# Regrouping the expert up-projection weight stream from eight pieces to four larger ones, with matching column dealing in the gather and new slot helpers

A Trainium2 kernel in raw Bass, reviewed for correctness before it was run.

## The reference

~~~python
import numpy as np
import jax, jax.numpy as jnp
from jax import lax
D_MODEL = 1024
BATCH = 1
SEQ = 256
DEPTH = 1
DEC_BATCH = 8
DEC_SEQ = 8
PAST_LEN = 2048
PAGE_SIZE = 128
MIX_WIDTH = D_MODEL
RET_WIDTH = MIX_WIDTH // 2
RET_HEADS = 4
RET_HEAD_DIM = RET_WIDTH // RET_HEADS
MLSTM_WIDTH = MIX_WIDTH - RET_WIDTH
MLSTM_HEADS = 4
MLSTM_HEAD_DIM = MLSTM_WIDTH // MLSTM_HEADS
CONV_WIDTH = 4
CHUNK = 128
ROPE_BASE = 10000.0
N_EXPERTS = 32
TOP_K = 4
D_FF = D_MODEL
SWIGLU_LIMIT = 7.0
SWIGLU_ALPHA = 1.702
EXPERT_BLOCK = 128
N_MOD = 6
EPS = 1e-6
PROJ_SIZES = (RET_WIDTH, RET_WIDTH, RET_WIDTH, RET_WIDTH, 2 * MLSTM_WIDTH, MLSTM_WIDTH, MLSTM_WIDTH, MLSTM_HEADS, MLSTM_HEADS)
PROJ_COLS = sum(PROJ_SIZES)
kernel_name = 'hybrid_retention_mlstm_moe_step'
def rms_norm(x, g):
    xf = x.astype(jnp.float32)
    y = xf * lax.rsqrt(jnp.mean(xf * xf, axis=-1, keepdims=True) + EPS)
    return (y * g.astype(jnp.float32)).astype(x.dtype)
def head_norm(x, g):
    mu = jnp.mean(x, axis=-1, keepdims=True)
    xc = x - mu
    var = jnp.mean(xc * xc, axis=-1, keepdims=True)
    return xc * lax.rsqrt(var + EPS) * g.astype(jnp.float32)
def rotary(x, pos):
    half = x.shape[-1] // 2
    inv_freq = jnp.power(ROPE_BASE, -jnp.arange(half, dtype=jnp.float32) / half)
    ang = pos.astype(jnp.float32)[:, None] * inv_freq[None, :]
    cos = jnp.cos(ang)[None, :, None, :]
    sin = jnp.sin(ang)[None, :, None, :]
    x1, x2 = x[..., :half], x[..., half:]
    return jnp.concatenate([x1 * cos - x2 * sin, x2 * cos + x1 * sin], axis=-1)
def to_chunks(x, L):
    B, T, H = x.shape[:3]
    x = x.reshape((B, T // L, L, H) + x.shape[3:])
    return jnp.moveaxis(x, (1, 2), (0, 3))
def from_chunks(x):
    x = jnp.moveaxis(x, (0, 3), (1, 2))
    B, NC, L, H = x.shape[:4]
    return x.reshape((B, NC * L, H) + x.shape[4:])
def retention(q, k, v, S0, log_gamma):
    T = q.shape[1]
    L = min(CHUNK, T)
    idx = jnp.arange(L, dtype=jnp.float32)
    rel = idx[:, None] - idx[None, :]
    decay = jnp.where(rel >= 0, jnp.exp(log_gamma[:, None, None] * jnp.maximum(rel, 0.0)), 0.0)
    q_decay = jnp.exp(log_gamma[:, None] * (idx + 1.0))[..., None]
    k_decay = jnp.exp(log_gamma[:, None] * (L - 1.0 - idx))[..., None]
    chunk_decay = jnp.exp(log_gamma * L)[:, None, None]
    def step(S, inp):
        qc, kc, vc = inp
        scores = jnp.einsum('bhid,bhjd->bhij', qc, kc) * decay
        out = jnp.einsum('bhij,bhje->bhie', scores, vc) + jnp.einsum('bhid,bhde->bhie', qc * q_decay, S)
        S = chunk_decay * S + jnp.einsum('bhjd,bhje->bhde', kc * k_decay, vc)
        return S, out
    S, out = lax.scan(step, S0, (to_chunks(q, L), to_chunks(k, L), to_chunks(v, L)))
    return S, from_chunks(out)
def mlstm(q, k, v, i_pre, log_f, C0, n0, m0):
    T = q.shape[1]
    L = min(CHUNK, T)
    causal = jnp.tril(jnp.ones((L, L), dtype=bool))
    def step(carry, inp):
        C, n, m = carry
        qc, kc, vc, ic, fc = inp
        b = jnp.cumsum(fc, axis=-1)
        d_log = jnp.where(causal, b[..., :, None] - b[..., None, :] + ic[..., None, :], -jnp.inf)
        inter_log = b + m[..., None]
        m_t = jnp.maximum(inter_log, jnp.max(d_log, axis=-1))
        w_intra = jnp.exp(d_log - m_t[..., None])
        w_inter = jnp.exp(inter_log - m_t)
        s = jnp.einsum('bhid,bhjd->bhij', qc, kc) * w_intra
        num = jnp.einsum('bhij,bhje->bhie', s, vc) + w_inter[..., None] * jnp.einsum('bhid,bhde->bhie', qc, C)
        den = jnp.sum(s, axis=-1) + w_inter * jnp.einsum('bhid,bhd->bhi', qc, n)
        h = num / jnp.maximum(jnp.abs(den), jnp.exp(-m_t))[..., None]
        b_last = b[..., -1]
        w_log = b_last[..., None] - b + ic
        m_new = jnp.maximum(b_last + m, jnp.max(w_log, axis=-1))
        w_k = jnp.exp(w_log - m_new[..., None])[..., None] * kc
        carry_decay = jnp.exp(b_last + m - m_new)
        C = carry_decay[..., None, None] * C + jnp.einsum('bhjd,bhje->bhde', w_k, vc)
        n = carry_decay[..., None] * n + jnp.sum(w_k, axis=2)
        return (C, n, m_new), h
    inputs = (to_chunks(q, L), to_chunks(k, L), to_chunks(v, L), to_chunks(i_pre, L), to_chunks(log_f, L))
    (C, n, m), h = lax.scan(step, (C0, n0, m0), inputs)
    return C, n, m, from_chunks(h)
def causal_conv(x, buf, w, b):
    T = x.shape[1]
    xp = jnp.concatenate([buf.astype(x.dtype), x], axis=1)
    y = b
    for j in range(CONV_WIDTH):
        y = y + w[j] * xp[:, j:j + T]
    return jax.nn.silu(y), xp[:, xp.shape[1] - (CONV_WIDTH - 1):]
def moe(x, w_router, b_router, w_up, b_up, w_down, b_down):
    T, D = x.shape
    logits = (x @ w_router + b_router).astype(jnp.float32)
    top_vals, top_idx = lax.top_k(logits, TOP_K)
    gates = jax.nn.softmax(top_vals, axis=-1)
    flat_e = top_idx.reshape(-1)
    order = jnp.argsort(flat_e)
    sorted_e = flat_e[order]
    tok = order // TOP_K
    counts = jnp.bincount(flat_e, length=N_EXPERTS)
    padded = (counts + EXPERT_BLOCK - 1) // EXPERT_BLOCK * EXPERT_BLOCK
    pad_end = jnp.cumsum(padded)
    pad_start = pad_end - padded
    start = jnp.cumsum(counts) - counts
    dest = pad_start[sorted_e] + (jnp.arange(T * TOP_K) - start[sorted_e])
    n_blocks = -(-(T * TOP_K) // EXPERT_BLOCK) + N_EXPERTS
    cap = n_blocks * EXPERT_BLOCK
    slot_tok = jnp.full((cap,), T, dtype=jnp.int32).at[dest].set(tok.astype(jnp.int32))
    block_e = jnp.minimum(jnp.searchsorted(pad_end, jnp.arange(n_blocks) * EXPERT_BLOCK, side='right'), N_EXPERTS - 1)
    x_pad = jnp.concatenate([x, jnp.zeros((1, D), x.dtype)], axis=0)
    xb = x_pad[slot_tok].reshape(n_blocks, EXPERT_BLOCK, D)
    def expert(args):
        xe, e = args
        hu = xe @ w_up[e] + b_up[e]
        gate = jnp.minimum(hu[:, :D_FF], SWIGLU_LIMIT)
        lin = jnp.clip(hu[:, D_FF:], -SWIGLU_LIMIT, SWIGLU_LIMIT)
        glu = gate * jax.nn.sigmoid(SWIGLU_ALPHA * gate)
        return ((lin + 1.0) * glu) @ w_down[e] + b_down[e]
    yb = lax.map(expert, (xb, block_e))
    y_sorted = yb.reshape(cap, D)[dest]
    weights = gates.reshape(-1)[order]
    out = jax.ops.segment_sum(y_sorted.astype(jnp.float32) * weights[:, None], tok, num_segments=T)
    return out.astype(x.dtype)
def layer(x, pos, c, S_ret, C, n, m, conv_buf, w_mod, b_mod, g_mix, g_ffn, w_in, b_igate, b_fgate, w_conv, b_conv, g_ret, g_mlstm, w_out, w_router, b_router, w_up, b_up, w_down, b_down):
    B, T, D = x.shape
    f32 = jnp.float32
    mod = (jax.nn.silu(c) @ w_mod + b_mod)[:, None, :]
    sh_a, sc_a, gt_a, sh_f, sc_f, gt_f = jnp.split(mod, N_MOD, axis=-1)
    h = rms_norm(x, g_mix) * (1.0 + sc_a) + sh_a
    p = h @ w_in
    cuts = [int(s) for s in np.cumsum(PROJ_SIZES)[:-1]]
    rq, rk, rv, rg, mqk, mv, mo, mi, mf = jnp.split(p, cuts, axis=-1)
    def heads(t, H):
        return t.astype(f32).reshape(B, T, H, -1)
    log_gamma = jnp.log1p(-jnp.exp2(-5.0 - jnp.arange(RET_HEADS, dtype=f32)))
    q_r = rotary(heads(rq, RET_HEADS), pos)
    k_r = rotary(heads(rk, RET_HEADS), pos) * RET_HEAD_DIM ** -0.5
    S_new, y_r = retention(q_r, k_r, heads(rv, RET_HEADS), S_ret.astype(f32), log_gamma)
    y_r = jax.nn.silu(rg.astype(f32)) * head_norm(y_r, g_ret).reshape(B, T, RET_WIDTH)
    qk, conv_new = causal_conv(mqk, conv_buf, w_conv, b_conv)
    mq, mk = jnp.split(qk, 2, axis=-1)
    i_pre = mi.astype(f32) + b_igate.astype(f32)
    log_f = jax.nn.log_sigmoid(mf.astype(f32) + b_fgate.astype(f32))
    C_new, n_new, m_new, y_m = mlstm(heads(mq, MLSTM_HEADS), heads(mk, MLSTM_HEADS) * MLSTM_HEAD_DIM ** -0.5, heads(mv, MLSTM_HEADS), i_pre, log_f, C.astype(f32), n.astype(f32), m.astype(f32))
    y_m = jax.nn.sigmoid(mo.astype(f32)) * head_norm(y_m, g_mlstm).reshape(B, T, MLSTM_WIDTH)
    mixed = jnp.concatenate([y_r, y_m], axis=-1).astype(x.dtype) @ w_out
    x = x + gt_a * mixed
    h2 = rms_norm(x, g_ffn) * (1.0 + sc_f) + sh_f
    x = x + gt_f * moe(h2.reshape(B * T, D), w_router, b_router, w_up, b_up, w_down, b_down).reshape(B, T, D)
    return x, S_new, C_new, n_new, m_new, conv_new
def setup_inputs(seed: int = 0) -> dict:
    key = jax.random.key(seed)
    ks = iter(jax.random.split(key, 32))
    f32 = jnp.float32
    def nrm(shape, scale):
        return jax.random.normal(next(ks), shape, f32) * scale
    return {
        'x_prompt': nrm((BATCH, SEQ, D_MODEL), 1.0),
        'x_sample': nrm((DEC_BATCH, DEC_SEQ, D_MODEL), 1.0),
        'c_prompt': nrm((BATCH, D_MODEL), 1.0),
        'c_sample': nrm((DEC_BATCH, D_MODEL), 1.0),
        'state_ret': nrm((DEPTH, DEC_BATCH, RET_HEADS, RET_HEAD_DIM, RET_HEAD_DIM), 0.5),
        'state_mlstm_c': nrm((DEPTH, DEC_BATCH, MLSTM_HEADS, MLSTM_HEAD_DIM, MLSTM_HEAD_DIM), 0.5),
        'state_mlstm_n': nrm((DEPTH, DEC_BATCH, MLSTM_HEADS, MLSTM_HEAD_DIM), 0.5),
        'state_mlstm_m': nrm((DEPTH, DEC_BATCH, MLSTM_HEADS), 1.0),
        'state_conv': nrm((DEPTH, DEC_BATCH, CONV_WIDTH - 1, 2 * MLSTM_WIDTH), 1.0),
        'w_mod': nrm((DEPTH, D_MODEL, N_MOD * D_MODEL), 0.5 * D_MODEL ** -0.5),
        'b_mod': nrm((DEPTH, N_MOD * D_MODEL), 0.02),
        'g_mix': 1.0 + nrm((DEPTH, D_MODEL), 0.02),
        'g_ffn': 1.0 + nrm((DEPTH, D_MODEL), 0.02),
        'w_in': nrm((DEPTH, D_MODEL, PROJ_COLS), D_MODEL ** -0.5),
        'b_igate': nrm((DEPTH, MLSTM_HEADS), 0.1),
        'b_fgate': jnp.linspace(3.0, 6.0, MLSTM_HEADS, dtype=f32)[None, :] + nrm((DEPTH, MLSTM_HEADS), 0.1),
        'w_conv': nrm((DEPTH, CONV_WIDTH, 2 * MLSTM_WIDTH), CONV_WIDTH ** -0.5),
        'b_conv': nrm((DEPTH, 2 * MLSTM_WIDTH), 0.02),
        'g_ret': 1.0 + nrm((DEPTH, RET_HEADS, RET_HEAD_DIM), 0.02),
        'g_mlstm': 1.0 + nrm((DEPTH, MLSTM_HEADS, MLSTM_HEAD_DIM), 0.02),
        'w_out': nrm((DEPTH, MIX_WIDTH, D_MODEL), MIX_WIDTH ** -0.5),
        'w_router': nrm((DEPTH, D_MODEL, N_EXPERTS), D_MODEL ** -0.5),
        'b_router': nrm((DEPTH, N_EXPERTS), 0.01),
        'w_up': nrm((DEPTH, N_EXPERTS, D_MODEL, 2 * D_FF), D_MODEL ** -0.5),
        'b_up': nrm((DEPTH, N_EXPERTS, 2 * D_FF), 0.02),
        'w_down': nrm((DEPTH, N_EXPERTS, D_FF, D_MODEL), D_FF ** -0.5),
        'b_down': nrm((DEPTH, N_EXPERTS, D_MODEL), 0.02),
        'g_final': 1.0 + nrm((D_MODEL,), 0.02),
    }
def reference(x_prompt, x_sample, c_prompt, c_sample, state_ret, state_mlstm_c, state_mlstm_n, state_mlstm_m, state_conv, w_mod, b_mod, g_mix, g_ffn, w_in, b_igate, b_fgate, w_conv, b_conv, g_ret, g_mlstm, w_out, w_router, b_router, w_up, b_up, w_down, b_down, g_final):
    f32 = jnp.float32
    bp, tp = x_prompt.shape[0], x_prompt.shape[1]
    ts = x_sample.shape[1]
    pos_p = jnp.arange(tp, dtype=jnp.int32)
    pos_s = PAST_LEN + jnp.arange(ts, dtype=jnp.int32)
    zero_ret = jnp.zeros((bp, RET_HEADS, RET_HEAD_DIM, RET_HEAD_DIM), f32)
    zero_c = jnp.zeros((bp, MLSTM_HEADS, MLSTM_HEAD_DIM, MLSTM_HEAD_DIM), f32)
    zero_n = jnp.zeros((bp, MLSTM_HEADS, MLSTM_HEAD_DIM), f32)
    zero_m = jnp.zeros((bp, MLSTM_HEADS), f32)
    zero_conv = jnp.zeros((bp, CONV_WIDTH - 1, 2 * MLSTM_WIDTH), x_prompt.dtype)
    xp, xs = x_prompt, x_sample
    new_p, new_s = [], []
    for l in range(DEPTH):
        lp = (w_mod[l], b_mod[l], g_mix[l], g_ffn[l], w_in[l], b_igate[l], b_fgate[l], w_conv[l], b_conv[l], g_ret[l], g_mlstm[l], w_out[l], w_router[l], b_router[l], w_up[l], b_up[l], w_down[l], b_down[l])
        xp, *st_p = layer(xp, pos_p, c_prompt, zero_ret, zero_c, zero_n, zero_m, zero_conv, *lp)
        xs, *st_s = layer(xs, pos_s, c_sample, state_ret[l], state_mlstm_c[l], state_mlstm_n[l], state_mlstm_m[l], state_conv[l], *lp)
        new_p.append(st_p)
        new_s.append(st_s)
    def stack(states, i):
        return jnp.stack([s[i] for s in states], axis=0)
    y_prompt = rms_norm(xp, g_final)
    y_sample = rms_norm(xs, g_final)
    return (y_prompt, y_sample, stack(new_p, 0), stack(new_p, 1), stack(new_p, 2), stack(new_p, 3), stack(new_p, 4), stack(new_s, 0), stack(new_s, 1), stack(new_s, 2), stack(new_s, 3), stack(new_s, 4))
_drawn_inputs = setup_inputs
def setup_inputs(seed=0):
    import zlib
    import numpy as np
    out = dict(_drawn_inputs(seed))
    spreads = {}
    factors = {'g_ffn': 3.414,
     'g_ret': 7.69,
     'g_mlstm': 8.0,
     'b_router': 5.831,
     'b_up': 8.0,
     'b_down': 33.583,
     'g_final': 9.349}
    for name, (base, spread) in spreads.items():
        noise = np.random.default_rng([zlib.crc32(name.encode()), seed]).standard_normal(out[name].shape)
        drawn = base * np.exp(spread * noise) if base else spread * noise
        out[name] = __import__('jax').numpy.asarray(drawn.astype(out[name].dtype))
    for name, factor in factors.items():
        out[name] = (out[name] * factor).astype(out[name].dtype)
    return out
~~~

## The kernel before

This version passed the check below.

Parts that the change does not touch are left out, as marked.

~~~python
import numpy as np
import concourse.bass as bass
from concourse import mybir
from contextlib import ExitStack
D = 1024
KD = D // 128
SEQ, NSEQ, TS = 256, 8, 8
NTOK = SEQ + NSEQ * TS
NT = 3
ROWS = [128, 128, 64]
H = 4
HD = 128
NE = 32
EPS = 1e-6
SCALE = HD ** -0.5
NEG = -1e30
PAST = 2048
BIG_BLOCK = 128
SIZES = (32, 64, 96, 128)
ROUNDS = -(-NTOK // BIG_BLOCK)
SLOT = 4096
def log_gamma():
    return np.log1p(-np.exp2(-5.0 - np.arange(H, dtype=np.float32))).astype(np.float32)
def constant_tables():
# ... lines 25 to 54 left out
    t["slots"] = np.tile(np.arange(1, ROUNDS * 128 + 1, dtype=f), (128, 1))
    t["biasrow"] = ((i[:, None] % 32 == np.arange(33)[None, :] % NE) & (i[:, None] // 32 != 1)).astype(f)
    t["eidx"] = np.tile(np.arange(32, dtype=f), (128, 1))
# ... lines 58 to 64 left out
def build(nc, a):
    F32, BF, I32, U32 = mybir.dt.float32, mybir.dt.bfloat16, mybir.dt.int32, mybir.dt.uint32
    ALU, ACT, AX = mybir.AluOpType, mybir.ActivationFunctionType, mybir.AxisListType
    X = AX.X
# ... lines 69 to 71 left out
    with ctx:
        WORDS = 53200
        mem = ctx.enter_context(nc.sbuf_tensor("mem", [128, WORDS], F32))
        psum = ctx.enter_context(nc.psum_tensor("psum", [128, 8, 512], F32))
        def at(off, *shape):
            n = int(np.prod(shape))
            assert off + n <= WORDS, (off, shape)
            v = mem[:, off:off + n]
            if len(shape) == 1:
                return v
            names = "abcd"[:len(shape)]
            return v.rearrange(f"p ({' '.join(names)}) -> p {' '.join(names)}",
                               **{k: s for k, s in zip(names, shape)})
        def at_bf(off, *shape):
            n = int(np.prod(shape))
            v = mem[:, off:off + n // 2].bitcast(BF)
            if len(shape) == 1:
                return v
            names = "abcd"[:len(shape)]
            return v.rearrange(f"p ({' '.join(names)}) -> p {' '.join(names)}",
                               **{k: s for k, s in zip(names, shape)})
        def slot8(s):
            return at(s * SLOT, 8, 512)
        def load_chunk(eng, n):
            return eng.dma_start(at(n % 4 * SLOT, SLOT), chunk_source(CH[n])).then_inc(loaded[n % 4], 16)
        cursor = [6 * SLOT]
        def take(n):
            o = cursor[0]
# ... lines 100 to 104 left out
        for k, v in tabs.items():
            const_off[k] = take(v.shape[1])
        CW = cursor[0] - C0
        def K(name, *shape):
            v = tabs[name]
            return at(const_off[name], *(shape or (v.shape[1],)))
        ident = K("ident")
        ones = K("ones")
        cT_off = take(KD * 32)
        cT = at(cT_off, KD, 32)
        P = at_bf(cT_off, NT, 128); bsel = at_bf(cT_off + 192, 128)
# ... lines 116 to 156 left out
        comb = at(o + 1280, 2, H, HD + 1)
        xg = at(o, KD, 128)
        Pg = at(o + 1024, NT, 128); G = at(o + 1408, NTOK)
        o += KD * NTOK
# ... lines 161 to 167 left out
        mo = at(o, NT, 512); rg = at(o + 1536, NT, 512); xin = at(o, NT, D)
        h2p = at_bf(o, 3, NT, D); o += 3072
        rq = at(o, NT, 512); crow = at(o, D)
        brow_late = at(o + 1024, 512); modr_late = at(o, 4, 128); nrm = at(o + 512, H, 128); o += 1536
# ... lines 172 to 183 left out
        gfin = li; yd_gated = sg; yd_last_gated = gt_
        yd_last = at(2 * SLOT, 2, 512); G_last = at(2 * SLOT + D, NTOK)
        assert o5 + 7168 + 1536 <= WORDS, o5 + 8704
        vaug = at(o, NT, H, HD + 1); o += NT * H * (HD + 1)
        Wm = at(o, NT, H, 128); o += 1536
        tmpA = at(o, H, 128); o += 512
        assert o <= WORDS, o
        o = 4 * SLOT
        S0_near = at(o, 2, NSEQ, HD + 1); brow = at(o, 512)
        o += 2 * NSEQ * (HD + 1)
        QM = at(o, 2, NSEQ, 72); QMF = at(o, 2, 576); o += 1152
# ... lines 195 to 198 left out
        km = at(o, NT, 512); o += 1536
        gtok = at(o, NT, 8); o += 24
        nrow = at(o, 128); o += 128
        mlS = at(o, H, NSEQ); o += 32
        assert o <= 6 * SLOT, o
        def vmask(i):
            return vmask0[:, i % 2]
        def S0(i):
            return S0_near[:, i] if i < 2 else at(2 * SLOT + (i - 2) * NSEQ * (HD + 1), NSEQ, HD + 1)
        SMALL, STORES = 7, 6
        LAST_ORDER = (2, 0, 1)
        CLEARED = 1
        SPLIT = [(0, 0), (1, 0), (0, 1), (2, 0), (1, 1), (0, 2), (2, 1), (1, 2), (2, 2)]
        def square_view(v, n):
            return v.rearrange("p h j -> p (h j)")[0:n, 0:H * n].rearrange("p (h j) -> p h j", h=H)
        def tmpA_v(n):
            return tmpA.rearrange("p h j -> p (h j)")[0:n, 0:H * n]
        sems = {}
        def S(name):
            if name not in sems:
                sems[name] = ctx.enter_context(nc.semaphore(name))
            return sems[name]
        loaded = [S(f"slot{c}_loaded") for c in range(4)]
        used = [S(f"slot{c}_used") for c in range(4)]
        UP, DOWN = 8, 4
        PIECES = UP + DOWN
        piece_in = [S(f"piece{c}_in") for c in range(PIECES)]
        piece_done = [S(f"piece{c}_done") for c in range(PIECES)]
        def piece_slot(c, *shape):
            return at(c * SLOT // 2, *shape)
        def by_size(eng, count, f):
            if count is None:
                f(SIZES[3])
                return
            with eng.If(count <= SIZES[1]):
                with eng.If(count <= SIZES[0]):
                    f(SIZES[0])
                with eng.Else():
                    f(SIZES[1])
                eng.nop()
            with eng.Else():
                with eng.If(count <= SIZES[2]):
                    f(SIZES[2])
                with eng.Else():
                    f(SIZES[3])
                eng.nop()
        def flat(bank0, n):
            return psum[:, bank0:bank0 + -(-n // 512), :].rearrange("p b n -> p (b n)")[:, 0:n]
        def rows_of(t):
            return flat(2 if t < 2 else 6, D)
        def chained(eng, name):
            n = [0]
            def step(ins):
                n[0] += 1
                ins.then_inc(S(name), 1)
                eng.wait_ge(S(name), n[0])
            return step
        COL = {"rq": 0, "rk": 512, "rv": 1024, "rg": 1536, "mqk0": 2048, "mqk1": 2560, "mv": 3072, "mo": 3584}
        CH = (["mod0", "mod1", "mod2", "mod3", "mqk0", "mod4", "mqk1", "mod5", "rq", "mod10", "rk", "mod11",
               "mv", "rv", "rg", "mo", "mod6", "mod7", "mod8", "mod9", "out0", "out1"])
        NCH = len(CH)
        USES = [len(range(c, NCH, 4)) for c in range(4)]
# ... lines 261 to 266 left out
        BANKS = 6
        OUTS = ["c", "mod0"] + [f"xnT{k}" for k in range(4)] + ["mod1"] + [f"xnT{k}" for k in range(4, KD)]
# ... lines 269 to 285 left out
        Q = {n: q for q, n in enumerate(OUTS)}
        NQ = len(OUTS)
        TURN_BANKS = (6, 7, 0, 1, 0, 1, 4, 5)
        GATE_ROWS = {4: 0, 5: 1, 10: 2, 11: 3}
        GATES_IN = 3
        GROUPS = [(0, 0), (1, 0), (0, 1), (1, 1), (0, 2), (1, 2)]
        def tok(t):
            return slice(128 * t, 128 * t + ROWS[t])
        block = ctx.enter_context(nc.Block())
        @block.sync
        def _(sp):
# ... lines 297 to 318 left out
                    sp.dma_start(gateF_s[0:64, :], a["gate_rows"][1:1 + NSEQ, D:2 * D].unsqueeze(1).to_broadcast([NSEQ, TS, D]))                        .then_inc(S("gates_in"), 16)
                if n == 18:
                    sp.wait_ge(S("evacuated"), Q["rT7"] + 1)
                    sp.dma_start(brow_late[0:12, :], a["b_mod"][0].rearrange("(n c) -> n c", n=12)).then_inc(S("brow_in"), 16)
                if n == 6:
                    sp.dma_start(at(C0 + 128, CW - 128), a["tables"][:, 128:CW]).then_inc(S("more_tables_in"), 16)
                    selectors = a["selectors"].rearrange("p (u t) -> p u t", u=4)
                    sp.dma_start(selS, selectors[:, :, SEQ:NTOK]).then_inc(S("sel_in"), 16)
                    sp.dma_start(wg.rearrange("p k n -> p (k n)"), a["gate_cols"]).then_inc(S("small_in"), 16)
                    sp.dma_start(wr.rearrange("p k n -> p (k n)"), a["router_rows"]).then_inc(S("small_in"), 16)
                    sp.dma_start(igf[:, 0:4], a["b_igate"][0].partition_broadcast(128)).then_inc(S("small_in"), 16)
                    sp.dma_start(igf[:, 4:8], a["b_fgate"][0].partition_broadcast(128)).then_inc(S("small_in"), 16)
                    sp.dma_start(brout, a["b_router"][0].partition_broadcast(128)).then_inc(S("small_in"), 16)
                    sp.dma_start(m0all[:, :, :], a["state_mlstm_m"][0].partition_broadcast(128)).then_inc(S("small_in"), 16)
                    sp.dma_start(m0tok[0:NSEQ * TS, :], a["state_mlstm_m"][0].unsqueeze(1).to_broadcast([NSEQ, TS, H]))\
                        .then_inc(S("small_in"), 16)
                if n >= 4:
                    sp.wait_ge(used[n % 4], n // 4)
                load_chunk(sp, n)
            for c in (2, 3):
                sp.wait_ge(used[c], USES[c])
            for i in range(2, 2 * H):
                load_state(i)
            def load_up(e, c):
                sp.dma_start(piece_slot(c, 2 * D), a["w_up"][0][e, 128 * c:128 * c + 128, :]).then_inc(piece_in[c], 16)
            def load_down(e, c):
                src = a["w_down"][0][e, 256 * c:256 * c + 256, :].rearrange("(p h) n -> p h n", h=2)
                sp.dma_start(piece_slot(UP + c, 2, D), src).then_inc(piece_in[UP + c], 16)
            def load_ups(e, it):
                for c in range(UP):
                    sp.wait_ge(piece_done[c], it)
                    load_up(e, c)
            def load_last(its):
                for c in range(DOWN):
                    sp.wait_ge(piece_done[c], its)
                    src = a["w_down"][0][NE - 1, 256 * c:256 * c + 256, :].rearrange("(p h) n -> p h n", h=2)
                    sp.dma_start(piece_slot(c, 2, D), src).then_inc(piece_in[c], 16)
            def load_downs(e, it):
                for c in range(DOWN):
                    sp.wait_ge(piece_done[UP + c], it)
                    load_down(e, c)
            for i in range(2 * H):
                sp.wait_ge(S("carriedS"), i + 1)
                dst = a["c_s"] if i >= H else a["ret_s"]
                sp.dma_start(dst[0][:, i % H].rearrange("b d e -> d b e"), S0(i)[:, :, 0:HD]).then_inc(S("S0_out"), 16)
            sp.wait_ge(S("S0_out"), 16 * 2 * H)
            for c in (2, 3, 4, 5, 0, 1):
                if c < 4:
                    sp.wait_ge(used[c], USES[c])
                elif c == 5:
                    sp.wait_ge(S("y_ready"), len(GROUPS))
                    sp.wait_ge(S("state_out"), 16 * STORES)
                for s in (2 * c, 2 * c + 1):
                    if s < UP:
                        load_up(0, s)
                    else:
                        load_down(0, s - UP)
            load_ups(1, 1)
            with sp.Fori(2, NE) as e:
                load_ups(e, e)
                load_downs(e - 1, e - 1)
            sp.wait_ge(S("counts_ready"), 1)
            most = sp.value_load(counts_i[0:1, NE + 2:NE + 3], min_val=0, max_val=NTOK)
            with sp.If(most > BIG_BLOCK):
                with sp.Fori(1, ROUNDS) as r:
                    load_ups(0, r * NE)
                    load_downs(NE - 1, r * NE - 1)
                    with sp.Fori(1, NE) as e:
                        load_ups(e, r * NE + e)
                        load_downs(e - 1, r * NE + e - 1)
                load_last(NE * ROUNDS)
            with sp.Else():
                load_last(NE)
            for i, t in enumerate(LAST_ORDER):
                sp.wait_ge(S("y_final"), i + 1)
                dst = a["y_prompt"][0][128 * t:128 * t + 128] if t < 2 else a["y_sample"].rearrange("b t d -> (b t) d")
                sp.dma_start(dst, x2[0:ROWS[t], t, :]).then_inc(S("y_out"), 16)
            sp.wait_ge(S("y_out"), 16 * 3)
            sp.wait_ge(S("state_out"), 16 * STORES)
        @block.tensor
        def _(pe):
# ... lines 400 to 410 left out
            def mod_product(n, bank, rows):
                m = int(CH[n][3:])
                w = take_chunk(n)
                for k in range(KD):
                    for t in range(4):
                        last = pe.matmul(psum[32 * t:32 * t + 32, bank, 0:128], cT[:, k, :],
                                         w[:, k, 128 * t:128 * t + 128], start=(k == 0), stop=False)
                last.then_inc(used[n % 4], 1)
                for t in range(4):
                    last = pe.matmul(psum[32 * t:32 * t + 32, bank, 0:128], ident[0:12, m:m + 1].to_broadcast([12, 32]),
                                     rows[0:12, 128 * t:128 * t + 128], start=False, stop=True)
                return last
            def mod_rows(name, n):
# ... lines 424 to 460 left out
            SPREADS = {("mv", 0): (0, 0), ("mv", 1): (0, 1), ("mv", 2): (1, 0), ("rv", 0): (1, 1),
# ... lines 462 to 640 left out
            def state_sample(i):
# ... lines 642 to 650 left out
                for u in range(2):
                    rows = slice(32 * u, 32 * u + 32)
                    last = pe.matmul(psum[:, 6 * (1 - i % 2) + u, :], kt[rows, 2, 128 * h:128 * h + 128],
                                     vmask(i)[rows].rearrange("p b e -> p (b e)"), start=True, stop=True)
# ... lines 655 to 747 left out
            def place_tile(t):
# ... lines 749 to 751 left out
                for s in range(t):
                    pe.matmul(psum[0:n, 5, 128 + 32 * t:160 + 32 * t], ones_bf[:, 0:n], route[:, s, :],
                              start=(s == 0), stop=False)
                pe.matmul(psum[0:n, 5, 128 + 32 * t:160 + 32 * t], tri_bf[0:n, 0:n], route[0:n, t, :],
                          start=(t == 0), stop=True)
# ... lines 757 to 785 left out
            pe.nop().then_inc(used[0], 1)
            out_product(2, 1)
            pe.wait_ge(S("outproj"), 6)
            pe.nop().then_inc(used[1], 1)
            route_tile(1)
            turn_rows(1)
            turn_normed(2)
            turn_logits(1)
            route_tile(2)
            turn_logits(2)
            turn_rows(2)
            for t in range(NT):
                place_tile(t)
            def gather_first():
                pe.wait_ge(S("h2p_zero"), 1)
                pe.wait_ge(S("P_ready"), 1)
                for b in range(2):
                    pe.matmul(psum[:, 4 + b, :], h2p[64:128, 0, 2, 0:128], h2p[64:128, 0, 2, 0:512],
                              start=True, stop=False)
                for part in range(3):
                    for t in range(NT):
                        pe.wait_ge(S(f"part{part}"), t + 1)
                        for k in range(KD):
                            last = pe.matmul(psum[:, 4 + k // 4, 128 * (k % 4):128 * (k % 4) + 128],
                                             h2p[:, part, t, 128 * k:128 * k + 128], P[:, t, :],
                                             start=False, stop=(part == 2 and t == NT - 1 and k % 4 == 3))
                last.then_inc(S("gathered"), 1)
            def gather(i, count, turned):
                def products(slots):
                    pe.wait_ge(S("P_ready"), i + 1)
                    for k in range(KD):
                        for part in range(3):
                            for t in range(NT):
                                last = pe.matmul(psum[:, 4 + k // 4, 128 * (k % 4):128 * (k % 4) + slots],
                                                 h2p[:, part, t, 128 * k:128 * k + 128], P[:, t, 0:slots],
                                                 start=(part == 0 and t == 0), stop=(part == 2 and t == NT - 1))
                    last.then_inc(S("gathered"), 1)
                if turned is not None:
                    pe.wait_ge(S("actT_ready"), turned)
                if count is None:
                    products(128)
                    return
                with pe.If(count <= 64):
                    products(64)
                with pe.Else():
                    products(128)
            def up_products(slots, weights):
                if slots in (32, 96):
                    w = weights.rearrange("p (l n) -> p l n", l=2)
                    return [(psum[32 * q:32 * q + 32, g, :], slice(32 * g, 32 * g + 32), w[:, :, 256 * q:256 * q + 256])
                            for g in range(slots // 32) for q in range(4)]
                if slots == 64:
                    return [(psum[64 * q:64 * q + 64, lin, :], slice(0, 64),
                             weights[:, D * lin + 512 * q:D * lin + 512 * q + 512])
                            for lin in range(2) for q in range(2)]
                return [(psum[:, b, :], slice(0, 128), weights[:, 512 * b:512 * b + 512]) for b in range(4)]
            def up(ig, it, slots):
                pe.wait_ge(S("xg_ready"), ig + 1)
                for c in range(UP):
                    pe.wait_ge(piece_in[c], 16 * (it + 1))
                    for out, cols, moving in up_products(slots, piece_slot(c, 2 * D)):
                        last = pe.matmul(out, xg[:, c, cols], moving, start=(c == 0), stop=False)
                    last.then_inc(piece_done[c], 1)
                pe.wait_ge(S("bsel_ready"), it + 1)
                for out, cols, moving in up_products(slots, bparts[:, 0:2 * D]):
                    last = pe.matmul(out, bsel[:, cols], moving, start=False, stop=True)
                last.then_inc(S("up_done"), 1)
            def turn_activations(it, slots):
                pe.wait_ge(S("act_ready"), it + 1)
                for j in range(KD * slots // 128):
                    last = pe.transpose(flat(4, D)[:, 128 * j:128 * j + 128],
                                        gt_.rearrange("p u (w i h) -> p u w h i", w=2, h=2)[:, j // 4, j // 2 % 2, j % 2, :],
                                        ident)
                last.then_inc(S("act_turned"), 1)
            def down(it, slots, end):
                home = 0 if end else UP
                tiles = 1 if slots == 96 else 128 // slots
                pieces = KD // tiles
                pe.wait_ge(S("actT_ready"), it + 2)
                pe.wait_ge(S("bsel_down_ready"), it + 1)
                for u in range(2):
                    pe.matmul(psum[0:slots, 6 + u, :], bsel_down[:, 0:slots],
                              bparts[:, 2 * D + 512 * u:2 * D + 512 * u + 512], start=True, stop=False)
                last = [None] * DOWN
                for j in range(pieces):
                    for u in range(2):
                        for q in range(tiles):
                            piece = q * pieces + j
                            c = piece // 2
                            if slots == 96:
                                turned = actT.rearrange("p j s -> p (j s)")[:, 0:8 * slots] \
                                    .rearrange("p (j s) -> p j s", j=KD)[:, piece, :]
                            else:
                                turned = actT[:, j, slots * q:slots * q + slots]
                            if last[c] is None:
                                pe.wait_ge(piece_in[home + c], 16 * (it + 2) if end else 16 * (it + 1))
                            last[c] = pe.matmul(psum[slots * q:slots * q + slots, 6 + u, :], turned,
                                                piece_slot(home + c, 2, D)[:, piece % 2, 512 * u:512 * u + 512],
                                                start=(j == 0 and q > 0), stop=(j == pieces - 1))
                for c in range(DOWN):
                    last[c].then_inc(piece_done[home + c], 1)
            def scatter(it, t):
                for u in range(2):
                    out = psum[:, (2, 0)[t] + u, :] if t < 2 else psum[64 * u:64 * u + 64, 3, :]
                    last = pe.matmul(out, G[:, tok(t)], yd[:, u, :], start=True, stop=True)
                last.then_inc(S("scattered"), 1)
            def turn_weights(n, bank):
                pe.wait_ge(S("Pg_ready"), n + 1)
                for t in range(NT):
                    rows = ROWS[t]
                    last = pe.transpose(psum[:, bank, tok(t)], Pg[0:rows, t, :], ident[0:rows, 0:rows])
                last.then_inc(S("Pg_turned"), 1)
            def expert(r, e, it, count, count_before, count_next):
                ig = r * (NE + 1) + e
                by_size(pe, count, lambda slots: up(ig, it, slots))
                gather(ig + 1, count_next, it + 1)
                pe.wait_ge(S("G_ready"), it + 1)
                pe.wait_ge(S("y_copied"), it + 1)
                pe.wait_ge(S("gate_ready"), it + 1)
                pe.wait_ge(S("lin_clipped"), it + 1)
                scatter(it, 0)
                scatter(it, 1)
# ... lines 908 to 912 left out
                if count is None:
                    by_size(pe, count_before, lambda slots: down(it - 1, slots, False))
                else:
                    with pe.If(e > 0):
                        by_size(pe, count_before, lambda slots: down(it - 1, slots, False))
                    with pe.Else():
                        pe.nop()
                pe.wait_ge(S("G_ready"), it + 2)
                pe.wait_ge(S("added"), 3 * it + 3 + CLEARED)
            def last_expert(its, count):
                turn_weights(its, 1)
                pe.wait_ge(S("y_copied"), its + 1)
                by_size(pe, count, lambda slots: down(its - 1, slots, True))
                pe.wait_ge(S("G_ready"), its + 1)
                for u in range(2):
                    pe.matmul(psum[64 * u:64 * u + 64, 0, :], G[:, tok(2)], yd[:, u, :], start=True, stop=False)
                pe.wait_ge(S("y_gated"), 2)
                for t in range(2):
                    for u in range(2):
                        pe.matmul(psum[:, 2 + 2 * t + u, :], G[:, tok(t)], yd_gated[:, u, :], start=True, stop=False)
                pe.wait_ge(S("G_ready"), its + 2)
                for u in range(2):
                    pe.wait_ge(S("y_copied"), its + 2 + u)
                    last = pe.matmul(psum[64 * u:64 * u + 64, 0, :], G_last[:, tok(2)], yd_last[:, u, :], start=False, stop=True)
                last.then_inc(S("last_scattered"), 1)
                pe.wait_ge(S("y_gated"), 4)
                for t in range(2):
                    for u in range(2):
                        last = pe.matmul(psum[:, 2 + 2 * t + u, :], G_last[:, tok(t)], yd_last_gated[:, u, :], start=False, stop=True)
                    last.then_inc(S("last_scattered"), 1)
            gather_first()
            pe.wait_ge(S("counts_ready"), 1)
            def count_at(i):
                where = slice(i, i + 1) if isinstance(i, int) else bass.ds(i, 1)
                return pe.value_load(counts_i[0:1, where], min_val=0, max_val=NTOK)
            with pe.Fori(0, NE) as e:
# ... lines 949 to 960 left out
        def _(act):
# ... lines 962 to 1025 left out
            DST = {"rq": rq, "rk": rk, "rv": rv, "rg": rg, "mo": mo}
# ... lines 1027 to 1145 left out
            def copy_logits(t):
                act.wait_ge(S("routerT"), t + 1)
                act.copy(lgT[0:32, tok(t)], psum[0:32, 4, tok(t)]).then_inc(S("lgT_ready"), 1)
            def take_part(t, part):
                n = ROWS[t]
                if part == 0:
                    act.wait_ge(S("h2_rows"), t + 1)
                    src = rows_of(t)[0:n]
                else:
                    act.wait_ge(S(f"rest{part - 1}"), t + 1)
                    src = yfin[0:n, t, :]
                act.copy(h2p[0:n, part, t, :], src).then_inc(S(f"part{part}"), 1)
            square_half(0, 0)
            square_half(0, 1)
# ... lines 1160 to 1177 left out
            def copy_gathered(i, count):
                def copy(slots):
                    act.wait_ge(S("gathered"), i + 1)
                    act.copy(xg[:, :, 0:slots], flat(4, D).rearrange("p (k s) -> p k s", k=KD)[:, :, 0:slots])\
                       .then_inc(S("xg_ready"), 1)
                if count is None:
# ... lines 1184 to 1194 left out
            def copy_turned(it, slots, down_before):
# ... lines 1196 to 1198 left out
                if down_before:
                    for c in range(DOWN):
                        act.wait_ge(piece_done[UP + c], it)
                if slots == 96:
                    by_piece = actT.rearrange("p j s -> p (j s)")[:, 0:n] \
# ... lines 1204 to 1216 left out
            def expert(r, e, it, count, count_next):
# ... lines 1218 to 1220 left out
                act.copy(yd.rearrange("p u n -> p (u n)"), flat(6, D)).then_inc(S("y_copied"), 1)
            def last_expert(its):
                act.wait_ge(S("Pg_turned"), its + 1)
                act.copy(G_last, psum[:, 1, 0:NTOK]).then_inc(S("G_ready"), 1)
                for c in range(DOWN):
                    act.wait_ge(piece_done[c], its + 1)
                act.copy(yd_last[:, 0, :], psum[:, 6, :]).then_inc(S("y_copied"), 1)
                act.wait_ge(S("y_gated"), 3)
# ... lines 1229 to 1236 left out
            def count_at(i):
                where = slice(i, i + 1) if isinstance(i, int) else bass.ds(i, 1)
                return act.value_load(counts_i[0:1, where], min_val=0, max_val=NTOK)
            count = count_at(1)
            take_up(0, 0, count, count_at(2))
            copy_weights(0)
            by_size(act, count, lambda slots: copy_turned(0, slots, False))
            act.nop().then_inc(S("y_copied"), 1)
            with act.Fori(1, NE) as e:
# ... lines 1246 to 1265 left out
        def _(pool):
# ... lines 1267 to 1278 left out
            def rstd(out, src, scale):
                step(pool.tensor_scalar(out, src, scale, EPS, ALU.mult, ALU.add))
                return pool.tensor_tensor(out, out, halves[0:out.shape[0], 0:out.shape[1]], ALU.pow)
            pool.wait_ge(S("squares"), 3)
            rstd(rs[:, 0:3], ss[:, 0:3], 1.0 / D).then_inc(S("rstd_ready"), 1)
# ... lines 1284 to 1293 left out
            pool.wait_ge(S("cbuf_ready"), 1)
            pool.memset(h2p[64:128, :, 2, :], 0.0).then_inc(S("h2p_zero"), 1)
            pool.wait_ge(S("h2p_zero"), 1)
            def mask_queries(i):
# ... lines 1298 to 1338 left out
            head_rstd(5)
            def split_bias(part):
                step(pool.tensor_copy(bias_parts[:, part, :], bias))
                first = (0, 64, 96)[part]
                if part < 2:
                    step(pool.tensor_tensor(bias, bias, bias_parts[:, part, :], ALU.subtract))
                for q in range(4):
                    pool.dma_start(bparts[first:first + NE, 768 * q:768 * q + 768],
                                   bias_parts[32 * q:32 * q + 32, part, :]).then_inc(S("bparts_in"), 16)
            def row_rstd(t):
                pool.wait_ge(S("squares"), 5 + 2 * t)
# ... lines 1350 to 1356 left out
            for t in range(NT):
                row_rstd(t)
                for part in ((0, 1), (2,), ())[t]:
                    split_bias(part)
            pool.wait_ge(S("h2_rows"), NT)
            pool.memset(G, 0.0)
            pool.wait_ge(S("residual"), 6)
            pool.memset(yd, 0.0).then_inc(S("yd_zero"), 1)
            def bias_column(e):
                col = bass.ds(e, 1) if not isinstance(e, int) else slice(e, e + 1)
                return K("biasrow")[:, col].to_broadcast([128, 128])
            def pick_up(e):
# ... lines 1369 to 1371 left out
            def expert(e, it):
                pool.wait_ge(piece_done[UP], it)
                pick_up(e + 1)
                pick_down(e)
# ... lines 1376 to 1395 left out
        def _(dve):
            step = chained(dve, "dve_step")
            TT, TSC, STT = dve.tensor_tensor, dve.tensor_scalar, dve.scalar_tensor_tensor
# ... lines 1399 to 1402 left out
            def modulate():
                step(STT(coefA, modT[:, 8:16, :], 1.0, parT[:, :, 5:6].to_broadcast([128, KD, 9]), ALU.add, ALU.mult))
                def seqs(v):
                    return v[:, :, SEQ:NTOK].rearrange("p k (b t) -> p k b t", b=NSEQ)
                def cols(v):
                    return v.unsqueeze(3).to_broadcast([128, KD, NSEQ, TS])
                step(TT(seqs(hT), seqs(xnT), cols(coefA[:, :, 1:9]), ALU.mult))
                shift = cols(modT[:, 0:8, 1:9])
                for k in range(KD):
                    TT(seqs(hT)[:, k], seqs(hT)[:, k], shift[:, k], ALU.add)
# ... lines 1413 to 1652 left out
            def residual(t, u):
                n = ROWS[t]
                dve.wait_ge(S("outproj"), 2 * t + u + 1)
                cols = slice(512 * u, 512 * u + 512)
                xs, gated = x2[0:n, t, cols], yfin[0:n, t, cols]
                if t < 2:
                    step(TT(gated, psum[0:n, 6 + u, :], gateA_p[:, cols], ALU.mult))
                else:
                    for v in range(2):
# ... lines 1662 to 1669 left out
            def modulate_tile(t):
# ... lines 1671 to 1678 left out
                def seqs(v):
                    return v.rearrange("p k (b t) -> p k b t", b=NSEQ)
                def cols(v):
                    return v.unsqueeze(3).to_broadcast([128, KD, NSEQ, TS])
                dst = seqs(hT[:, :, SEQ:NTOK])
                step(TT(dst, seqs(src[:, :, 0:64]), cols(coefF[:, :, 1:9]), ALU.mult))
                TT(dst, dst, cols(modT[:, 24:32, 1:9]), ALU.add).then_inc(S("h2_ready"), 1)
            def leave_rest(t, part):
                n = ROWS[t]
                dve.wait_ge(S(f"part{part}"), t + 1)
                rest = yfin[0:n, t, :]
                if part == 0:
                    TT(rest, rows_of(t)[0:n], h2p[0:n, 0, t, :], ALU.subtract).then_inc(S("rest0"), 1)
                else:
                    TT(h2p[0:n, 2, t, :], rest, h2p[0:n, 1, t, :], ALU.subtract).then_inc(S("part2"), 1)
            def choose(t):
                n = ROWS[t]
# ... lines 1696 to 1787 left out
            def add_scattered(it):
# ... lines 1789 to 1793 left out
                dve.wait_ge(S("added"), 3 * it + 3 + CLEARED)
            def finish(its):
                finish_step = chained(dve, "finish_step")
                dve.wait_ge(S("y_copied"), its + 1)
                for u in range(2):
                    TT(yd_gated[:, u, :], yd[:, u, :], gateF_p[:, 512 * u:512 * u + 512], ALU.mult)\
                        .then_inc(S("y_gated"), 1)
                finish_step(dve.tensor_copy(acc[0:64, 2, 512:D], acc[64:128, 2, 0:512]))
                for t in LAST_ORDER:
# ... lines 1803 to 1805 left out
                    finish_step(TT(x2[0:n, t, :], x2[0:n, t, :], acc[0:n, t, :], ALU.add))
                for c in range(DOWN):
                    dve.wait_ge(piece_done[c], its + 1)
                TT(yd_last_gated[:, 1, :], psum[:, 7, :], gateF_p[:, 512:D], ALU.mult).then_inc(S("y_gated"), 1)
                dve.wait_ge(S("y_copied"), its + 2)
                TT(yd_last_gated[:, 0, :], yd_last[:, 0, :], gateF_p[:, 0:512], ALU.mult).then_inc(S("y_gated"), 1)
                dve.wait_ge(S("last_scattered"), 1)
                for u in range(2):
                    cols = slice(512 * u, 512 * u + 512)
                    last = TT(acc[0:64, 2, cols], psum[64 * u:64 * u + 64, 0, :], gateF_s[0:64, cols], ALU.mult)
                finish_step(last)
                TT(x2[0:64, 2, :], x2[0:64, 2, :], acc[0:64, 2, :], ALU.add).then_inc(S("x3_ready"), 1)
# ... lines 1818 to 1830 left out
            for t in range(NT):
# ... lines 1832 to 1835 left out
                step(TSC(gate[0:n, t, 0:NE], pexp[0:n, t, :], nmax[0:n, t:t + 1], None, ALU.mult))
            for part in range(3):
                dve.wait_ge(S(f"part{part}"), NT)
            dve.memset(acc, 0.0).then_inc(S("added"), 1)
            dve.wait_ge(S("added"), CLEARED)
# ... lines 1841 to 1868 left out
_OUTS = [("y_prompt", (1, SEQ, D)), ("y_sample", (NSEQ, TS, D)),
# ... lines 1870 to 1873 left out
def kernel(**inputs):
# ... lines 1875 to 1878 left out
    def give(name, v):
        v = np.ascontiguousarray(v)
        arrays[f"in_{name}"] = v
        aps[name] = nc.dram_tensor(f"in_{name}", v.shape, mybir.dt.from_np(v.dtype), kind="ExternalInput").ap()
# ... lines 1883 to 1898 left out
    for name, shape in _OUTS:
        aps[name] = nc.dram_tensor(f"out_{name}", shape, mybir.dt.float32, kind="ExternalOutput").ap()
    aps["gate_rows"] = nc.dram_tensor("gate_rows", (32, 2 * D), mybir.dt.float32, kind="Internal").ap()
# ... lines 1902 to 1905 left out
~~~

## The change

The up-projection weights of each expert are now fetched in four DMAs of 256 rows instead of eight of 128, so each partition receives two adjacent rows as one 16 KiB run. To match this layout, the gather takes every second column of `h2p` through `dealt(k)`, so chunk `2 * c + h` of `xg` pairs with half `h` of piece `c`. The single `piece_slot` helper becomes `up_slot`, `down_slot` and `last_slot`. The last expert's down weights still land in the first two slots once the up weights there have been used.

~~~diff
--- before.py
+++ after.py
@@ -219,14 +219,20 @@
                 sems[name] = ctx.enter_context(nc.semaphore(name))
             return sems[name]
         loaded = [S(f"slot{c}_loaded") for c in range(4)]
         used = [S(f"slot{c}_used") for c in range(4)]
-        UP, DOWN = 8, 4
+        UP, DOWN = 4, 4
         PIECES = UP + DOWN
         piece_in = [S(f"piece{c}_in") for c in range(PIECES)]
         piece_done = [S(f"piece{c}_done") for c in range(PIECES)]
-        def piece_slot(c, *shape):
+        def up_slot(c, *shape):
+            return at(c * SLOT, *shape)
+        def down_slot(c, *shape):
+            return at(4 * SLOT + c * SLOT // 2, *shape)
+        def last_slot(c, *shape):
             return at(c * SLOT // 2, *shape)
+        def dealt(k):
+            return slice(256 * (k // 2) + k % 2, 256 * (k // 2) + 256, 2)
         def by_size(eng, count, f):
             if count is None:
                 f(SIZES[3])
                 return
@@ -339,21 +345,22 @@
                 sp.wait_ge(used[c], USES[c])
             for i in range(2, 2 * H):
                 load_state(i)
             def load_up(e, c):
-                sp.dma_start(piece_slot(c, 2 * D), a["w_up"][0][e, 128 * c:128 * c + 128, :]).then_inc(piece_in[c], 16)
+                src = a["w_up"][0][e, 256 * c:256 * c + 256, :].rearrange("(p h) n -> p h n", h=2)
+                sp.dma_start(up_slot(c, 2, 2 * D), src).then_inc(piece_in[c], 16)
             def load_down(e, c):
                 src = a["w_down"][0][e, 256 * c:256 * c + 256, :].rearrange("(p h) n -> p h n", h=2)
-                sp.dma_start(piece_slot(UP + c, 2, D), src).then_inc(piece_in[UP + c], 16)
+                sp.dma_start(down_slot(c, 2, D), src).then_inc(piece_in[UP + c], 16)
             def load_ups(e, it):
                 for c in range(UP):
                     sp.wait_ge(piece_done[c], it)
                     load_up(e, c)
             def load_last(its):
                 for c in range(DOWN):
-                    sp.wait_ge(piece_done[c], its)
+                    sp.wait_ge(piece_done[c // 2], its)
                     src = a["w_down"][0][NE - 1, 256 * c:256 * c + 256, :].rearrange("(p h) n -> p h n", h=2)
-                    sp.dma_start(piece_slot(c, 2, D), src).then_inc(piece_in[c], 16)
+                    sp.dma_start(last_slot(c, 2, D), src).then_inc(piece_in[c], 16)
             def load_downs(e, it):
                 for c in range(DOWN):
                     sp.wait_ge(piece_done[UP + c], it)
                     load_down(e, c)
@@ -367,13 +374,13 @@
                     sp.wait_ge(used[c], USES[c])
                 elif c == 5:
                     sp.wait_ge(S("y_ready"), len(GROUPS))
                     sp.wait_ge(S("state_out"), 16 * STORES)
-                for s in (2 * c, 2 * c + 1):
-                    if s < UP:
-                        load_up(0, s)
-                    else:
-                        load_down(0, s - UP)
+                if c < UP:
+                    load_up(0, c)
+                else:
+                    load_down(0, 2 * c - 8)
+                    load_down(0, 2 * c - 7)
             load_ups(1, 1)
             with sp.Fori(2, NE) as e:
                 load_ups(e, e)
                 load_downs(e - 1, e - 1)
@@ -806,9 +813,9 @@
                     for t in range(NT):
                         pe.wait_ge(S(f"part{part}"), t + 1)
                         for k in range(KD):
                             last = pe.matmul(psum[:, 4 + k // 4, 128 * (k % 4):128 * (k % 4) + 128],
-                                             h2p[:, part, t, 128 * k:128 * k + 128], P[:, t, :],
+                                             h2p[:, part, t, dealt(k)], P[:, t, :],
                                              start=False, stop=(part == 2 and t == NT - 1 and k % 4 == 3))
                 last.then_inc(S("gathered"), 1)
             def gather(i, count, turned):
                 def products(slots):
@@ -816,9 +823,9 @@
                     for k in range(KD):
                         for part in range(3):
                             for t in range(NT):
                                 last = pe.matmul(psum[:, 4 + k // 4, 128 * (k % 4):128 * (k % 4) + slots],
-                                                 h2p[:, part, t, 128 * k:128 * k + 128], P[:, t, 0:slots],
+                                                 h2p[:, part, t, dealt(k)], P[:, t, 0:slots],
                                                  start=(part == 0 and t == 0), stop=(part == 2 and t == NT - 1))
                     last.then_inc(S("gathered"), 1)
                 if turned is not None:
                     pe.wait_ge(S("actT_ready"), turned)
@@ -842,10 +849,11 @@
             def up(ig, it, slots):
                 pe.wait_ge(S("xg_ready"), ig + 1)
                 for c in range(UP):
                     pe.wait_ge(piece_in[c], 16 * (it + 1))
-                    for out, cols, moving in up_products(slots, piece_slot(c, 2 * D)):
-                        last = pe.matmul(out, xg[:, c, cols], moving, start=(c == 0), stop=False)
+                    for h in range(2):
+                        for out, cols, moving in up_products(slots, up_slot(c, 2, 2 * D)[:, h, :]):
+                            last = pe.matmul(out, xg[:, 2 * c + h, cols], moving, start=(c + h == 0), stop=False)
                     last.then_inc(piece_done[c], 1)
                 pe.wait_ge(S("bsel_ready"), it + 1)
                 for out, cols, moving in up_products(slots, bparts[:, 0:2 * D]):
                     last = pe.matmul(out, bsel[:, cols], moving, start=False, stop=True)
@@ -857,9 +865,9 @@
                                         gt_.rearrange("p u (w i h) -> p u w h i", w=2, h=2)[:, j // 4, j // 2 % 2, j % 2, :],
                                         ident)
                 last.then_inc(S("act_turned"), 1)
             def down(it, slots, end):
-                home = 0 if end else UP
+                home, place = (0, last_slot) if end else (UP, down_slot)
                 tiles = 1 if slots == 96 else 128 // slots
                 pieces = KD // tiles
                 pe.wait_ge(S("actT_ready"), it + 2)
                 pe.wait_ge(S("bsel_down_ready"), it + 1)
@@ -879,9 +887,9 @@
                                 turned = actT[:, j, slots * q:slots * q + slots]
                             if last[c] is None:
                                 pe.wait_ge(piece_in[home + c], 16 * (it + 2) if end else 16 * (it + 1))
                             last[c] = pe.matmul(psum[slots * q:slots * q + slots, 6 + u, :], turned,
-                                                piece_slot(home + c, 2, D)[:, piece % 2, 512 * u:512 * u + 512],
+                                                place(c, 2, D)[:, piece % 2, 512 * u:512 * u + 512],
                                                 start=(j == 0 and q > 0), stop=(j == pieces - 1))
                 for c in range(DOWN):
                     last[c].then_inc(piece_done[home + c], 1)
             def scatter(it, t):
~~~

## The check

The check is the build for the chip, then a run in the instruction-level simulator with its race detector on. The run must end, and the outputs must be finite and agree with the reference within bounds. The ways it can end:

A. it passes
B. a data race: two accesses to the same memory (SBUF, PSUM or DRAM) that nothing orders, a PSUM bank conflict among them
C. a semaphore race: a wait that different increments can meet, or an increment or clear that is not ordered with a wait and can change what the wait sees
D. deadlock or hang: instructions wait on each other for ever, whether the build finds the cycle, the simulator stops, or the run times out
E. NaN or inf turns up in an output or on the way
F. wrong values: finite, but they differ from the reference by more than the check allows
G. a read of memory that was never written or still holds another tile's data, or an access out of bounds
H. the build refuses the kernel: no space, an operand or instruction that the hardware rules do not allow, or a check of the builder such as low-precision accumulation
I. the chip stops the program with an error

## The review, before the run

**Layout.** `load_up` puts row `256*c + 2*p + h` on partition p, half h. `dealt(2*c + h)` names columns `256*c + h + 2*p`. For h = 1 the slice runs from 1 to 256 by 2, which is 128 columns, the same as h = 0. Both `gather_first` and `gather` use it, and `up` reads `xg[:, 2 * c + h, cols]` against half h. The contraction is therefore complete and correctly paired. The bias product does not depend on the order. The stationary operand now steps by two bf16 elements, which is legal provided the AP accepts a stepped slice.

**Accumulation flags.** `start=(c + h == 0)` is true only for the first chunk, and the bias product still stops the group. `last` is the final matmul of h = 1, so `piece_done[c]` covers both halves.

**Addresses.** `up_slot(c)` covers words 4096c to 4096c+4095. `down_slot(c)` starts at 16384 + 2048c, the old place. `last_slot(0)` and `last_slot(1)` fill `up_slot(0)`; `last_slot(2)` and `last_slot(3)` fill `up_slot(1)`. `yd_last` and `G_last` stay at 2*SLOT, outside these four.

**First loads.** c = 4 gives downs 0 and 1, and c = 5 gives downs 2 and 3. Each c below 4 loads one whole slot after `used[c]`. This is safe.

**Renumbered semaphores.** `piece_done[UP]` in the pool, and `piece_done[UP + c]` in act and `load_downs`, still name the down pieces. `down` with `end` uses indices 0 to 3, which exist. Its waits at `16 * (it + 2)` equal 16*(its+1), matching one extra load per semaphore.

**Steady loop.** `load_ups` waits on `piece_done[c]` before it reloads slot c and increments `piece_in[c]`. Slot and semaphore share an index, so each wait on `piece_in[c]` has one possible set of increments.

**Least trusted place: `load_last`.** It now waits on `piece_done[c // 2]` but still increments `piece_in[c]`. The wait protects the bytes, because `last_slot(c)` lies inside `up_slot(c // 2)`. It no longer protects the semaphore.

Take its = 32. PE, in the last `up` with it = 31, finishes piece 0 and raises `piece_done[0]` to 32. It then waits for `piece_in[1]` to reach 512.

SP sees `piece_done[0] >= 32` and issues the last loads for c = 0 and c = 1. The second adds 16 to `piece_in[1]`. Nothing on SP has waited for `load_up(31, 1)` to land, nor for PE to pass its wait at 512. That semaphore is only known to be at 496. Two DMAs now feed it, and the wait at 512 can be met by increments from either.

The same holds for c = 2 and c = 3. `piece_done[1] >= 32` releases increments of `piece_in[2]` and `piece_in[3]` before PE has passed its own waits at 512 on them. Only c = 0 remains ordered.

The old code waited on `piece_done[c]`, which PE raises after its wait on `piece_in[c]`, so this could not happen.

Issuing both DMAs from SP does not help. The Trainium skill, in "DMA: Bandwidth & Descriptors", says completion is not FIFO per issuing engine and that two in-flight DMAs sharing a semaphore can satisfy a wait early. `load_downs(30, 30)` only waits for down 29, which says nothing about up 31. The path through `ROUNDS` has the same gap with its = 96. No other line closes it.

If the detector treated one queue's completions as ordered, the run would pass with right values, since the bytes themselves are guarded.

**Deadlock.** The load order is unchanged in kind, and no wait needs a later load.

A 0.20, B 0.06, C 0.65, D 0.02, E 0.01, F 0.02, G 0.01, H 0.03, I 0.00

Forecast: C

## The result

The version failed with a semaphore race.

~~~text
SemaphoreRace: PE (I-1960) waits for semaphore $109 piece1_in >= 512, which can be met by SP (I-183) (incremented it to 512) and also by SP (I-336) (incremented it to 528): on hardware the wait may pass after either.
~~~

## The repair

A later version passed the same check. Against the failing version:

~~~diff
--- before.py
+++ after.py
@@ -353,19 +353,19 @@
                 sp.dma_start(down_slot(c, 2, D), src).then_inc(piece_in[UP + c], 16)
             def load_ups(e, it):
                 for c in range(UP):
                     sp.wait_ge(piece_done[c], it)
                     load_up(e, c)
             def load_last(its):
                 for c in range(DOWN):
                     sp.wait_ge(piece_done[c // 2], its)
                     src = a["w_down"][0][NE - 1, 256 * c:256 * c + 256, :].rearrange("(p h) n -> p h n", h=2)
-                    sp.dma_start(last_slot(c, 2, D), src).then_inc(piece_in[c], 16)
+                    sp.dma_start(last_slot(c, 2, D), src).then_inc(S(f"last{c}_in"), 16)
             def load_downs(e, it):
                 for c in range(DOWN):
                     sp.wait_ge(piece_done[UP + c], it)
                     load_down(e, c)
             for i in range(2 * H):
                 sp.wait_ge(S("carriedS"), i + 1)
                 dst = a["c_s"] if i >= H else a["ret_s"]
                 sp.dma_start(dst[0][:, i % H].rearrange("b d e -> d b e"), S0(i)[:, :, 0:HD]).then_inc(S("S0_out"), 16)
             sp.wait_ge(S("S0_out"), 16 * 2 * H)
@@ -880,19 +880,22 @@
                         for q in range(tiles):
                             piece = q * pieces + j
                             c = piece // 2
                             if slots == 96:
                                 turned = actT.rearrange("p j s -> p (j s)")[:, 0:8 * slots] \
                                     .rearrange("p (j s) -> p j s", j=KD)[:, piece, :]
                             else:
                                 turned = actT[:, j, slots * q:slots * q + slots]
                             if last[c] is None:
-                                pe.wait_ge(piece_in[home + c], 16 * (it + 2) if end else 16 * (it + 1))
+                                if end:
+                                    pe.wait_ge(S(f"last{c}_in"), 16)
+                                else:
+                                    pe.wait_ge(piece_in[UP + c], 16 * (it + 1))
                             last[c] = pe.matmul(psum[slots * q:slots * q + slots, 6 + u, :], turned,
                                                 place(c, 2, D)[:, piece % 2, 512 * u:512 * u + 512],
                                                 start=(j == 0 and q > 0), stop=(j == pieces - 1))
                 for c in range(DOWN):
                     last[c].then_inc(piece_done[home + c], 1)
             def scatter(it, t):
                 for u in range(2):
                     out = psum[:, (2, 0)[t] + u, :] if t < 2 else psum[64 * u:64 * u + 64, 3, :]
                     last = pe.matmul(out, G[:, tok(t)], yd[:, u, :], start=True, stop=True)
~~~

## Which parts matter

Each of these was run through the same check:

- only the part of the repair at lines 362 to 362 (from `sp.dma_start(last_slot(c, 2, D), src).then_inc(piece_in[c], 16)`) of the failing version: deadlocked ("DeadlockException: Deadlock detected! / simulate(): machine quiescent with 46 timeline(s) still parked — deadlock: /   core 0 I-343: parked on SemWait { wait: SyncWait { sync_type: semaphore, id: 153, ant_name: Some("y_final"), wait_mode: sem_ge_imm, wait_value: Some(1), wait_reg: None }, receive_overhead_ns: 0 }")
- only the part of the repair at lines 889 to 889 (from `pe.wait_ge(piece_in[home + c], 16 * (it + 2) if end else 16 * (it + 1)`) of the failing version: failed with a semaphore race, as before

## Why

**The fault.** `load_last` waits on one semaphore and raises another that, for c above 0, this wait does not protect:

`sp.wait_ge(piece_done[c // 2], its)`
`sp.dma_start(last_slot(c, 2, D), src).then_inc(piece_in[c], 16)`

The wait fits the bytes. `last_slot(c)` lies inside `up_slot(c // 2)`, and `piece_done[c // 2]` says that PE has finished reading that slot. For c = 1, 2 and 3 it says nothing of PE's own wait on `piece_in[c]` in `up`.

**The arithmetic, for `piece_in[1]`.** `load_up(0, 1)` brings it to 16 and `load_ups(1, 1)` to 32. The trips e = 2 to 31 of `sp.Fori(2, NE)` add 16 each, so the last trip brings it to 512. PE waits for that value in `up` with it = 31, since `16 * (it + 1)` is 512.

PE takes the pieces in order. It finishes piece 0 and raises `piece_done[0]` to 32; in program order its wait on `piece1_in` comes after that. In `load_last(32)` that same value releases both c = 0 and c = 1. The DMA for c = 1 takes `piece_in[1]` from 512 to 528. Nothing on SP has waited for `load_up(31, 1)` to land or for PE to pass 512.

These are the two SP increments in the message, "incremented it to 512" and "incremented it to 528". The second must come from `load_last`. The only other code that adds to `piece_in[1]` after 512 is `load_ups` in the rounds loop, which first waits for `piece_done[1]` to reach 32. PE raises that after passing its wait.

By the same code, c = 2 and c = 3 are released by `piece_done[1]`, which PE can raise before it has passed its waits on `piece_in[2]` and `piece_in[3]`. The run stopped at piece 1, so those were not shown. Only c = 0 stayed ordered.

**The repair.** The last loads now raise `S(f"last{c}_in")`, and `down` with `end` waits for 16 on it. Every increment of `piece_in[c]` from the second load onward again follows a wait on `piece_done[c]`. Each new semaphore takes one increment at run time, because only one branch of the `If`/`Else` runs `load_last`. This is a cure: the early load cannot count towards the wait for the up weights.

Both parts are needed, as the runs show:

- With line 362 alone the kernel deadlocks. In code order, SP runs `load_last` and then waits for `y_final`. PE's `down` in `last_expert` comes before the final outputs. It still waits for `piece_in[c]` to reach `16 * (it + 2)`, which is 528 with it = 31. Those semaphores now stop at 512, so SP's wait for `y_final` is never met. The tool names the `y_final` wait; that PE is the holder is read from the code.
- With line 889 alone the semaphore race remains, because `load_last` still adds to `piece_in[c]`.

In the branch without `end`, `piece_in[UP + c]` is the old index written out, because `home` is `UP` there. `dealt`, `down_slot` and the gather changes are untouched by the repair and have no part in this fault. `up_slot` is untouched too, though its doubled size is what led the wait to `c // 2`.

Restoring the wait on `piece_done[c]` in `load_last` should also order the increments, at the price of later loads. It was not run.

## On a chip

It could do harm on a chip, although no chip run is shown. The Trainium skill, in "DMA: Bandwidth & Descriptors", says the 16 engines of a DMA finish independently and that early completions of a second DMA on the same semaphore can fill the count of the first. By the code, PE could then multiply with part of `up_slot(1)` still holding the previous expert's weights, which would give wrong values and no error.

## The review in hindsight

The review forecast C and named the very wait in the message. The deciding step was to separate the two things a wait can protect: "The wait protects the bytes, because `last_slot(c)` lies inside `up_slot(c // 2)`. It no longer protects the semaphore."

It then worked its = 32 through PE's order of pieces and found the wait at 512 for c = 1 open to a second DMA. The tool reported that wait, with SP increments to 512 and to 528.

It also checked whether `load_downs(30, 30)` or issue from one engine might order the two loads, and closed both. Its claims about c = 2, c = 3 and the rounds path follow from the code, but the run did not show them. The layout, flags and addresses it called safe are unchanged in the later version that passed. No real flaw stands out.

## What to carry to other kernels

When a buffer is remapped and a producer's wait is renumbered to match, check the wait twice: once for the bytes being overwritten and once for the semaphore that the new DMA raises. Before a DMA adds to a semaphore, check that the consumer has passed every earlier wait on it, or that the increments which those waits count have all landed; matching totals do not show that. If the earlier load is to be kept, give it a semaphore of its own and change both the increment and the wait, since changing one alone deadlocked in one run and left the race in the other.
